# A change to a kernel

A Trainium2 kernel in Tile. Each change is traced through the code before it is run; then its result is given, and at the end why.

## The inputs

From the reference program:

~~~python
D_MODEL = 1024
BATCH = 1
SEQ = 2048
DEPTH = 1
CTX_LEN = 256
GRID_W = 64
D_INNER = 2 * D_MODEL
W_POOL = D_INNER // 2
W_SSD = D_INNER - W_POOL
POOL_WINDOWS = (2, 4, 8, 16)
N_POOL_GROUPS = len(POOL_WINDOWS)
POOL_GROUP_W = W_POOL // N_POOL_GROUPS
SSD_HEADDIM = 64
SSD_HEADS = W_SSD // SSD_HEADDIM
SSD_GROUPS = 4
SSD_HEADS_PER_GROUP = SSD_HEADS // SSD_GROUPS
D_STATE = 128
D_CONV = 4
CONV_LEFT = D_CONV // 2
CHUNK = 128
N_DIR = 2
GN = SSD_GROUPS * D_STATE
CONV_DIM = W_SSD + 2 * GN
OFF_POOL_Z = W_POOL
OFF_SSD_Z = 2 * W_POOL
OFF_XBC = 2 * W_POOL + W_SSD
OFF_DT = OFF_XBC + CONV_DIM
PROJ_DIM = OFF_DT + N_DIR * SSD_HEADS
EPS = 1e-6
kernel_name = "hybrid_pool_ssd_prefix_dit_block"
_first_inputs = setup_inputs
_narrow_inputs = setup_inputs
~~~

The reference program's inputs, by name, type and shape:

~~~text
x: float32 [1, 2048, 1024]
c: float32 [1, 1024]
ctx: float32 [1, 256, 1024]
c_ctx: float32 [1024]
norm_w: float32 [1, 1024]
w_ada: float32 [1, 1024, 3072]
b_ada: float32 [1, 3072]
w_in: float32 [1, 1024, 5152]
conv_w: float32 [1, 4, 2048]
conv_b: float32 [1, 2048]
a_log: float32 [1, 2, 16]
dt_bias: float32 [1, 2, 16]
d_skip: float32 [1, 16]
ssd_norm_w: float32 [1, 1024]
pool_w: float32 [1, 4, 256, 256]
pool_scale: float32 [1, 1024]
w_out: float32 [1, 2048, 1024]
final_norm_w: float32 [1024]
~~~

## The kernel

This version passes the check below. Parts that the changes do not touch are left out, as marked.

~~~python
from contextlib import ExitStack
import concourse.bass as bass
import concourse.tile as tile
from concourse import mybir
from concourse.masks import make_identity
from concourse._compat import with_exitstack
F32 = mybir.dt.float32
F32R = mybir.dt.float32r
AF = mybir.ActivationFunctionType
ALU = mybir.AluOpType
PSUM = bass.MemoryType.PSUM
DRAM = bass.MemoryType.DRAM
EPS = 1e-6
T = 2048
NCH = 16
NC2 = 18
WINDOWS = (2, 4, 8, 16)
@with_exitstack
def hybrid_block(ctx, tc, d, out):
    nc = tc.nc
    P = 128
    cpool = ctx.enter_context(tc.tile_pool(name="cpool", bufs=1))
    hmp = ctx.enter_context(tc.tile_pool(name="hmp", bufs=4))
    psum = ctx.enter_context(tc.tile_pool(name="psum", bufs=4, space=PSUM))
    drp = ctx.enter_context(tc.tile_pool(name="drp", bufs=1, space=DRAM))
    def slot(name, shape, dt):
        return hmp.tile(shape, dt, tag="slot", name=name)
    def pp(name):
        return psum.tile([P, 512], F32, tag="pp", name=name)
    def aux(name):
        return psum.tile([P, 512], F32, tag="aux", name=name)
    def const(name, shape, src=None, dt=F32, pool=None):
        t = (pool or cpool).tile(shape, dt, tag=name, bufs=1, name=name)
        if src is not None:
            nc.sync.dma_start(t, src)
        return t
    def dram(name, shape):
        return drp.tile(shape, F32, tag=name, name=name)
    def mm(o, l, r, start, stop):
        nc.tensor.matmul(o, l, r, start=start, stop=stop)
    s_xt = dram("s_xt", [NC2 * P, 1024])
# ... lines 42 to 54 left out
    rpool = rstack.enter_context(tc.tile_pool(name="rawp", bufs=2, side="right"))
    wpool = wstack.enter_context(tc.tile_pool(name="wpool", bufs=2, side="right"))
    dstack = ExitStack()
    dp = dstack.enter_context(tc.tile_pool(name="dtp", bufs=1, side="right"))
    cstack = ExitStack()
    cp = cstack.enter_context(tc.tile_pool(name="convp", bufs=3, side="right"))
    start = ExitStack()
    sp = start.enter_context(tc.tile_pool(name="startp", bufs=2))
    ccol = const("ccol", [P, 8, 2], d["ccol"])
    ident = const("ident", [P, P])
    make_identity(nc, ident)
    ones = sp.tile([P, P], F32, tag="ones", bufs=1, name="ones")
# ... lines 67 to 73 left out
    srow = sp.tile([P, 8, 32], F32, tag="srow", bufs=1, name="srow")
    nc.gpsimd.memset(srow, 0.0)
    def exp_table(after):
        with tc.issue_after(after.ins):
            nc.scalar.preload_act_table_set("natural_log_exp_and_others")
    exp_table(nc.scalar.activation(scol, ccol, AF.Silu))
    nc.vector.tensor_copy(srow[:, :, 0:2], scol)
    def rsqrt(pool, ms, n, nm):
        v = pool.tile([P, n], F32, tag="rv", name=f"rv{nm}")
        t = pool.tile([P, 2, n], F32, tag="rt", name=f"rt{nm}")
        *_, r = logrsqrt(pool, ms, v, t, n, nm, nc.vector)
        return r
    def logrsqrt(pool, ms, v, t, n, nm, eng):
        r = pool.tile([P, n], F32, tag="rr", name=f"rr{nm}")
# ... lines 88 to 95 left out
        nc.scalar.activation(r, r, AF.Exp, scale=-0.5)
# ... lines 97 to 103 left out
        eng.tensor_tensor(r, r, v, op=ALU.mult)
        yield r
    def diag(r, n, nm):
        dg = cp.tile([P, 512], F32, tag="cacc", name=f"dg{nm}")[:, 0:n * P]
        for j in range(n):
            nc.scalar.activation(dg[:, j * P:(j + 1) * P], ident, AF.Copy, scale=r[:, j:j + 1])
        return dg
    def ada_rows(ps, wa, k):
        for j in range(4):
            nc.tensor.matmul(ps[32 * j:32 * j + 32, :], srow[:, k, :], wa[:, j * 512:(j + 1) * 512],
                             start=k == 0, stop=k == 7, tile_position=(0, 32 * j), skip_group_check=True)
    class Tokens:
        def __init__(s, h, n, src, who, nm, raw=None, share=6):
            s.share = share
            s.h, s.n, s.src, s.who, s.nm, s.whole = h, n, src, who, nm, raw
        def load(s):
            nc.sync.dma_start(s.whole, s.src)
        def raw(s, k):
            if s.whole is not None:
                return s.whole[:, k, :]
            if k % 2 == 0:
                s.piece = rpool.tile([P, 2, s.n], F32, tag="wraw", name=f"raw_{s.nm}_{k}")
                nc.sync.dma_start(s.piece, s.src[:, k:k + 2, :])
            return s.piece[:, k % 2, :]
        def square(s, k):
            eng, first = (nc.gpsimd, 0) if k < s.share else (nc.vector, s.share)
            start = k == first
            sq = sp.tile([P, s.n], F32, tag=f"sqa{first > 0}" if start else "sq", bufs=1 if start else 2,
                         name=f"sq_{s.nm}_{k}")
            s.last = nc.scalar.activation(sq, s.raw(k), AF.Square, scale=1.0 / 32.0)
            if start:
                s.acc[first] = sq
            else:
                eng.tensor_tensor(s.acc[first], s.acc[first], sq, op=ALU.add)
        def squares(s):
            s.acc = {}
            order = (6, 7, 0, 1, 2, 3, 4, 5) if s.share == 6 else (4, 5, 0, 1, 6, 7, 2, 3)
            for k in order:
                s.square(k)
                yield
            nc.vector.tensor_tensor(s.acc[0], s.acc[0], s.acc[s.share], op=ALU.add)
        def mean(s):
            s.ms = aux(f"ms_{s.nm}")
            nt = s.n // P
            for j in range(nt):
                mm(s.ms[:, j:j + 1], s.acc[0][:, j * P:(j + 1) * P], ones[:, 0:1], True, True)
            v = sp.tile([P, nt], F32, tag="rv", name=f"rv{s.nm}")
            t = sp.tile([P, 2, nt], F32, tag="rt", name=f"rt{s.nm}")
            for r in logrsqrt(sp, s.ms[:, 0:nt], v, t, nt, s.nm, nc.vector if s.nm in ("c", "l0") else nc.gpsimd):
                yield
            s.dg = diag(r, nt, s.nm)
        def spread(s):
            s.pr = aux(f"rstd_{s.nm}")
            mm(s.pr[:, 0:s.n], ones, s.dg, True, True)
        def modulate(s):
            w = slice(s.who, s.who + 1)
            tts = []
            for k in range(10):
                if k < 8:
                    tt = sp.tile([P, s.n], F32, tag="tt", bufs=3, name=f"tt_{s.nm}_{k}")
# ... lines 164 to 171 left out
    def raw_weights(src, nm):
        raw = rpool.tile([P, 8, P], F32, tag="wraw", name=f"wraw_{nm}")
        nc.sync.dma_start(raw, src)
        return raw
    def split_weights(raw, nm, eng=nc.gpsimd):
        w = wpool.tile([P, 2, 8, P], F32R, tag="w", name=f"w_{nm}")
        nc.scalar.copy(w[:, 0], raw)
        eng.tensor_tensor(w[:, 1], raw, w[:, 0].bitcast(F32), op=ALU.subtract)
        return w
    def weights(src, nm):
        return split_weights(raw_weights(src, nm), nm)
    def project(ps, w, hm, between=None):
        for k in range(8):
            if between:
                between()
            mm(ps, w[:, 0, k, :], hm[:, 0, k, :], k == 0, False)
            mm(ps, w[:, 0, k, :], hm[:, 1, k, :], False, False)
            mm(ps, w[:, 1, k, :], hm[:, 0, k, :], False, k == 7)
    def project_dt(hm, n, c0, nm):
        ps = pp(f"pdt_{nm}")
        for k in range(8):
            mm(ps[:, 0:n], wd[:, k, :], hm[:, 0, k, :], k == 0, False)
            mm(ps[:, 0:n], wd[:, k, :], hm[:, 1, k, :], False, k == 7)
        yield
        dtc = sp.tile([64, 512], F32, tag="sq", name=f"dtc_{nm}")
        nc.scalar.copy(dtc[:, 0:n], ps[0:64, 0:n])
        yield
        pt = aux(f"pt_{nm}")
        for i in range(n // P):
            mm(pt[:, i * 32:(i + 1) * 32], dtc[:, i * P:(i + 1) * P], eye2, True, True)
        yield
        nc.vector.tensor_copy(dt_raw[:, c0:c0 + n // P, :].rearrange("p c h -> p (c h)"), pt[:, 0:n // 4])
    def conv_store(acc, u, ct, c0, n):
        if ct < 12:
            nc.vector.transpose(u[:, 0:n], acc)
            dst, col = (s_xt, ct * P) if ct < 8 else (s_bt, (ct - 8) * P)
            dst = dst[c0 * P:c0 * P + n, :].rearrange("(b j) c -> j b c", j=32)
            for a in range(4):
                nc.sync.dma_start(dst[:, :, col + 32 * a:col + 32 * a + 32],
                                  u[32 * a:32 * a + 32, 0:n].rearrange("j (b i) -> j b i", i=32))
        if ct >= 8:
            g, j = (ct - 8) % 4, (ct - 8) // 4
            nc.scalar.dma_start(s_bc[c0:c0 + n // P, g, :, j, :].rearrange("c p t -> p c t"),
                                acc.rearrange("p (c t) -> p c t", t=P))
    def conv(u, n, ct, c0):
        acc = cp.tile([P, 512], F32, tag="cacc", name=f"cacc_{ct}_{c0}")[:, 0:n]
        nc.scalar.activation(acc, u[:, 0:n], AF.Identity, scale=conv_w[:, ct, 0:1], bias=conv_b[:, ct:ct + 1])
        for k in range(1, 4):
            nc.vector.scalar_tensor_tensor(acc, u[:, k:k + n], conv_w[:, ct, k:k + 1], acc,
                                           op0=ALU.mult, op1=ALU.add)
        nc.scalar.activation(acc, acc, AF.Silu)
        conv_store(acc, u, ct, c0, n)
    class Columns:
        def __init__(s, ct):
            s.ct, s.u, s.ready, s.ps = ct, None, [], {}
        def spill(s, ps, c0, n):
            u = cp.tile([P, 516], F32, tag="u", bufs=5, name=f"us{s.ct}_{c0}")[:, 0:n]
            nc.scalar.copy(u, ps[:, 0:n])
            nc.sync.dma_start(s_raw[s.ct, :, c0:c0 + n], u)
        def recall(s, b):
            u = cp.tile([P, 516], F32, tag="u", bufs=5, name=f"ur{s.ct}_{b}")
            n = 256 if b == 4 else 512
            lo, hi = (0 if b in (0, 4) else 2), (0 if b in (3, 4) else 1)
            if not lo:
                nc.gpsimd.memset(u[:, 0:2], 0.0)
            if not hi:
                nc.gpsimd.memset(u[:, n + 2:n + 3], 0.0)
            nc.sync.dma_start(u[:, 2 - lo:n + 2 + hi], s_raw[s.ct, :, 512 * b - lo:512 * b + n + hi])
            conv(u, n, s.ct, 4 * b)
        def context(s):
            s.pc = pp(f"pc{s.ct}")
            project(s.pc[:, 0:256], s.w, hc)
        def context_out(s):
            u = cp.tile([P, 516], F32, tag="u", bufs=5, name=f"uc{s.ct}")
            nc.gpsimd.memset(u[:, 0:2], 0.0)
            nc.gpsimd.memset(u[:, 258:260], 0.0)
            nc.scalar.copy(u[:, 2:258], s.pc[:, 0:256])
            s.ready.append((u, 256, s.ct, 16))
        def block(s, b):
            s.ps[b] = pp(f"px{s.ct}_{b}")
            project(s.ps[b], s.w, hm[b])
        def block_out(s, b):
            u = cp.tile([P, 516], F32, tag="u", bufs=5, name=f"u{s.ct}_{b}")
            nc.scalar.copy(u[:, 2:514], s.ps[b])
            if b == 0:
                nc.gpsimd.memset(u[:, 0:2], 0.0)
            else:
                nc.gpsimd.tensor_copy(u[:, 0:2], s.u[:, 512:514])
                nc.gpsimd.tensor_copy(s.u[:, 514:515], u[:, 2:3])
                s.ready.append((s.u, 512, s.ct, 4 * (b - 1)))
            if b == 3:
                nc.gpsimd.memset(u[:, 514:515], 0.0)
                s.ready.append((u, 512, s.ct, 12))
            s.u = u
        def conv(s):
            while s.ready:
                conv(*s.ready.pop(0))
    hc = dp.tile([P, 2, 8, 256], F32R, tag="hc", name="hc")
    dt_raw = const("dt_raw", [P, NC2, 32], pool=dp)
    wd = sp.tile([P, 8, P], F32R, tag="wd", bufs=1, name="wd")
    ctxt = Tokens(hc, 256, d["ctxT"], 1, "c", wpool.tile([P, 8, 256], F32, tag="w", name="xc"))
# ... lines 273 to 275 left out
    def latent(b, raw=None):
        tok.append(Tokens(None, 512, d["xT"][b], 0, f"l{b}", raw, (4, 4, 6, 6)[b]))
        if raw is not None:
            tok[b].load()
    def latent_slot(b):
        tok[b].h = slot(f"hm{b}", [P, 2, 8, 512], F32R)
        hm.append(tok[b].h)
    xs = slot("xs", [P, 2, 8, 512], F32)
    maps_wl = [cp.tile([P, 516], F32, tag="u", bufs=5, name=f"wl{g}")[:, 0:512].rearrange("p (a b) -> p a b", a=2)
               for g in range(4)]
    def map_input(g):
        src = cu[:, 2048 * g:2048 * g + 2048] if g < 2 else xs[:, 1, 4 * g - 8:4 * g - 4].rearrange("p a b -> p (a b)")
        return src.rearrange("p (a b) -> p a b", a=2)
    def map_result(g):
        return cu[:, 2048 * (g ^ 2):2048 * (g ^ 2) + 2048].rearrange("p (k t) -> p k t", k=8)
    def map_load(g):
        nc.sync.dma_start(maps_wl[g], d["pool_w"][g])
        nc.sync.dma_start(map_input(g), d["w_uT"][g])
    def pool_map(g):
        for k in range(8):
            ps = pp(f"pw{g}_{k}")
            for a in range(2):
                mm(ps[:, 0:256], map_input(g)[:, a, k * P:(k + 1) * P], maps_wl[g][:, a, :], a == 0, a == 1)
            nc.scalar.copy(map_result(g)[:, k, :], ps[:, 0:256])
    def map_store(g):
        for a in range(2):
            nc.sync.dma_start(s_wp[2 * g + a], map_result(g)[:, :, a * P:(a + 1) * P])
    def load_ada(k):
        nc.sync.dma_start(ada[k // 4][:, k % 4, :], d["w_ada"][k * P:(k + 1) * P, 0:2048])
    cols = [Columns(ct) for ct in range(16)]
    map_load(0)
    latent(0, xs[:, 0])
    ctxt.load()
    map_load(1)
    norm_w = const("norm_w", [P, 8], d["norm_w"], pool=dp)
# ... lines 311 to 319 left out
    draw = cp.tile([P, 516], F32, tag="u", bufs=5, name="draw")[:, 0:256].rearrange("p (k h) -> p k h", k=8)
# ... lines 321 to 326 left out
    conv_b = const("conv_b", [P, 16], d["conv_b"], pool=dp)
    dtb_row = const("dtb_row", [P, 32], d["dt_bias"].broadcast_to([P, 32]), pool=dp)
    a_row = const("a_row", [P, 32], d["a_log"].broadcast_to([P, 32]), pool=dp)
    nc.vector.memset(wd.bitcast(F32), 0.0)
    pm = pp("pm")
    pool_map(0)
    squares = tok[0].squares()
    for _ in range(4):
        next(squares)
    def rows(*ks):
        for k in ks:
            ada_rows(pm, ada[k // 4][:, k % 4, :], k)
    for _ in squares:
        pass
    chain = tok[0].mean()
    next(chain)
    for _ in ctxt.squares():
        pass
    for _ in chain:
        pass
    pool_map(1)
    tok[0].spread()
    rows(0, 1)
    for _ in ctxt.mean():
# ... lines 351 to 356 left out
    rows(4, 5)
    ctxt.spread()
    cols[0].w = split_weights(raws[0], "x0")
    rows(6, 7)
    pmc = aux("pmc")
    mrow = sp.tile([P, 512], F32, tag="tt", bufs=3, name="mrow")
    nc.vector.tensor_copy(mrow, pm)
    for i in range(4):
        nc.tensor.transpose(pmc[:, i * P:(i + 1) * P], mrow[:, i * P:(i + 1) * P], ident)
    nc.vector.tensor_tensor(mod.rearrange("p (j i) w -> p j i w", i=4),
                            pmc.rearrange("p (i j w) -> p j i w", i=4, j=4)[:, :, :, 0:2],
                            b_mod.rearrange("p (j i) -> p j i", i=4).unsqueeze(3).broadcast_to([P, 4, 4, 2]),
                            op=ALU.add)
    nc.vector.scalar_tensor_tensor(acol, mod[:, 8:16, :], 1.0,
                                   norm_w.unsqueeze(2).broadcast_to([P, 8, 2]),
                                   op0=ALU.add, op1=ALU.mult)
    cols[1].w = split_weights(raws[1], "x1")
# ... lines 374 to 387 left out
    def ahead(*blocks):
        for b in blocks:
            yield from tok[b].squares()
            yield from tok[b].mean()
            tok[b].spread()
    for b in range(4):
        if b > 0:
# ... lines 395 to 418 left out
    tabs = ctx.enter_context(tc.tile_pool(name="tabs", bufs=1))
# ... lines 420 to 426 left out
    af_t = const("af_t", n4, pool=tabs)
    ee_t = const("ee_t", n4, pool=tabs)
    dec_t = const("dec_t", n4, pool=tabs)
    nrb_t = const("nrb_t", [P, NCH, 16], pool=tabs)
    def dt_tables():
        nc.vector.tensor_tensor(
            dt_t.rearrange("p d c h -> p c d h"), dt_raw.rearrange("p c (d h) -> p c d h", h=16),
            dtb_row.rearrange("p (d h) -> p d h", h=16).unsqueeze(1).broadcast_to([P, NC2, 2, 16]), op=ALU.add)
        u, z, q = ee_t, dec_t, af_t
        nc.vector.scalar_tensor_tensor(u, dt_t, -1.0, dt_t, op0=ALU.mult, op1=ALU.max)
        yield
        nc.scalar.activation(u, u, AF.Exp, scale=-1.0)
        nc.scalar.activation(a_row, a_row, AF.Exp)
        yield
        nc.vector.tensor_scalar(z, u, 2.0, None, op0=ALU.add)
# ... lines 442 to 449 left out
        nc.vector.scalar_tensor_tensor(dt_t, dt_t, 0.0, q, op0=ALU.max, op1=ALU.add)
        adt = ee_t
        nc.vector.tensor_scalar(a_row, a_row, -1.0, None, op0=ALU.mult)
        nc.vector.tensor_tensor(
            adt, dt_t, a_row.rearrange("p (d h) -> p d h", h=16).unsqueeze(2).broadcast_to(n4), op=ALU.mult)
        for s, tri in ((0, triU), (1, triL)):
            ps = aux(f"cum{s}")
            mm(ps[:, 0:288], tri, adt[:, s].rearrange("p c h -> p (c h)"), True, True)
            nc.vector.tensor_copy(af_t[:, s].rearrange("p c h -> p (c h)"), ps[:, 0:288])
        nc.sync.dma_start(s_af, af_t)
        nc.sync.dma_start(dec_t[:, 0], s_af[127:128, 0].broadcast_to([P, NC2, 16]))
        nc.sync.dma_start(dec_t[:, 1], s_af[0:1, 1].broadcast_to([P, NC2, 16]))
        nc.vector.tensor_scalar(nrb_t, af_t[:, 1, 0:NCH, :], -1.0, None, op0=ALU.mult)
        yield
        nc.scalar.activation(ee_t, af_t, AF.Exp)
        nc.scalar.activation(dec_t, dec_t, AF.Exp)
        for s in range(2):
            for a in range(2):
                pt = aux(f"rowt{s}{a}")
                nc.tensor.transpose(
                    pt[:, 0:P], af_t[:, s, 8 * a:8 * a + 8, :].rearrange("p c h -> p (c h)"), ident)
                rt = cp.tile([P, 516], F32, tag="u", bufs=5, name=f"rt{s}{a}")
                rt = rt[:, 0:P]
# ... lines 473 to 475 left out
    gp = gstack.enter_context(tc.tile_pool(name="gatep", bufs=1))
    gacc = gp.tile([P, 1024], F32, tag="gacc", name="gacc")
    def gate_row(k):
        wg = rpool.tile([P, 1024], F32, tag="wraw", name=f"wg{k}")
# ... lines 480 to 484 left out
        if k == 7:
            brow = rpool.tile([1, 1024], F32, tag="wraw", name="brow")
            nc.sync.dma_start(brow, d["b_g"])
            nc.vector.tensor_tensor(gacc[0:1, :], gacc[0:1, :], brow, op=ALU.add)
            for j in range(2):
                gb = aux(f"gb{j}")
                mm(gb, allone, gacc[:, 512 * j:512 * j + 512], True, True)
                nc.scalar.copy(gacc[:, 512 * j:512 * j + 512], gb)
    def prep(k):
        hi, lo = room[:, k % 2, 0, :], room[:, k % 2, 1, :]
        raw = lo.bitcast(F32)
        nc.sync.dma_start(raw, d["w_out"][k * P:(k + 1) * P, :])
        leave()
        nc.vector.scalar_tensor_tensor(raw, raw, rowscale[:, k:k + 1], gacc, op0=ALU.mult, op1=ALU.mult)
        nc.scalar.copy(hi, raw)
        nc.gpsimd.tensor_tensor(lo, raw, hi.bitcast(F32), op=ALU.subtract)
        done.append((s_wo[k], room[:, k % 2]))
    done = []
    def leave():
        for dst, w in done:
            nc.sync.dma_start(dst, w.bitcast(F32))
        done.clear()
# ... lines 507 to 509 left out
    for ct in range(2, 16):
# ... lines 511 to 518 left out
        elif ct == 12:
            room = dp.tile([P, 2, 8, 256], F32R, tag="hc", name="wos")
# ... lines 521 to 536 left out
    tabs2 = ctx.enter_context(tc.tile_pool(name="tabs2", bufs=1))
    dskip = const("dskip", [P, 16], d["d_skip"].broadcast_to([P, 16]), pool=tabs2)
    mcol = const("mcol", [P, 1], pool=tabs2)
    nc.vector.memset(mcol, 1.0 / 256.0)
    hst = const("hst", [P, 4, 256], pool=tabs2)
    def h4(t):
        return t.rearrange("p (h q) -> p h q", q=64)
    def decb(s, c, g):
        return dec_t[:, s, c, 4 * g:4 * g + 4].unsqueeze(2).broadcast_to([P, 4, 64])
    def sweep(bp):
        items = [(c, g) for g in range(4) for c in (16, 17)]
        items += [(c, g) for c in range(NCH - 1, -1, -1) for g in range(4)]
        hb, s0, held = {}, {}, []
        w_t = const("w_t", n4, pool=bp)
        for s, l in ((0, 127), (1, 0)):
            nc.sync.dma_start(w_t[:, s], s_af[l:l + 1, s].broadcast_to([P, NC2, 16]))
        nc.vector.tensor_tensor(w_t, w_t, af_t, op=ALU.subtract)
        yield
        with tc.issue_after(silus[-1].ins):
            nc.scalar.activation(w_t, w_t, AF.Exp)
        nc.vector.tensor_tensor(w_t, w_t, dt_t, op=ALU.mult)
        def fetch(c, g):
            xt = bp.tile([P, 256], F32, tag="xt", bufs=3, name=f"xt{c}_{g}")
            nc.sync.dma_start(xt, s_xt[c * P:c * P + P, 256 * g:256 * g + 256])
            bl = bp.tile([P, P], F32, tag="bl", bufs=3, name=f"bl{c}_{g}")
            nc.sync.dma_start(bl, s_bt[c * P:c * P + P, P * g:P * g + P])
            return xt, bl
        def first(c, g, xt, bl):
            bt = bp.tile([P, 2, P], F32R, tag="bt", name=f"bt{c}_{g}")
            nc.scalar.copy(bt[:, 0], bl)
            nc.vector.tensor_tensor(bt[:, 1], bl, bt[:, 0].bitcast(F32), op=ALU.subtract)
            xw = bp.tile([P, 2, 4, 64], F32, tag="xw", name=f"xw{c}_{g}")
            for s in range(2):
                nc.vector.tensor_tensor(
                    xw[:, s], h4(xt),
                    w_t[:, s, c, 4 * g:4 * g + 4].unsqueeze(2).broadcast_to([P, 4, 64]), op=ALU.mult)
            xw = xw.rearrange("p s h q -> p (s h q)")
            xh = bp.tile([P, 512], F32R, tag="xh", name=f"xh{c}_{g}")
            nc.scalar.copy(xh, xw)
            xr = bp.tile([P, 512], F32R, tag="xr", name=f"xr{c}_{g}")
            nc.gpsimd.tensor_tensor(xr, xw, xh.bitcast(F32), op=ALU.subtract)
            tk = bp.tile([P, 2, 256], F32, tag="tk", bufs=3, name=f"tkw{c}_{g}") if c < NCH else None
            if c < NCH:
                nc.gpsimd.tensor_tensor(h4(tk[:, 0, :]), h4(xt),
                                        dskip[:, 4 * g:4 * g + 4].unsqueeze(2).broadcast_to([P, 4, 64]), op=ALU.mult)
            return tk, bt, xh, xr
        def second(c, g, tk, bt, xh, xr):
            ps = aux(f"st{c}_{g}")
            mm(ps, bt[:, 0], xh, True, False)
            mm(ps, bt[:, 1], xh, False, False)
            mm(ps, bt[:, 0], xr, False, True)
            if c == 16:
                s0[g] = bp.tile([P, 512], F32, tag="xw", name=f"s0_{g}")
                nc.scalar.copy(s0[g], ps)
                return
            if c == 17:
                nc.vector.tensor_tensor(h4(hst[:, g]), h4(s0[g][:, 0:256]), decb(0, 17, g), op=ALU.mult)
                nc.vector.tensor_tensor(hst[:, g], hst[:, g], ps[:, 0:256], op=ALU.add)
                hb[g] = bp.tile([P, 256], F32, tag="hb", bufs=5, name=f"hb_{g}")
                nc.vector.tensor_tensor(h4(hb[g]), h4(ps[:, 256:512]), decb(1, 16, g), op=ALU.mult)
                nc.vector.tensor_tensor(hb[g], hb[g], s0[g][:, 256:512], op=ALU.add)
                return
            nc.scalar.copy(tk[:, 1, :], ps[:, 0:256])
            nc.scalar.dma_start(s_tok[c, g, :, 0:2, :], tk)
            nc.sync.dma_start(s_tok[c, g, :, 2, :], hb[g])
            if c > 0:
                nh = bp.tile([P, 256], F32, tag="hb", bufs=5, name=f"hb{c}_{g}")
# ... lines 604 to 606 left out
        fetched = [fetch(*items[0])]
        for k, it in enumerate(items):
            if k + 1 < len(items):
                fetched.append(fetch(*items[k + 1]))
# ... lines 611 to 616 left out
    def z_product(w, j, b, between=None):
        ps = pp(f"pz{j}_{b}")
        project(ps, w, hm[b], between)
        return ps
    def z_gate(t, ps, j, b):
        silu = nc.scalar.activation(t, ps, AF.Silu)
        nc.scalar.dma_start(s_bc[4 * b:4 * b + 4, j // 2, :, 2 + j % 2, :].rearrange("c p t -> p c t"),
                            t.rearrange("p (c t) -> p c t", t=P))
        return silu
    def z_block(ep, w, j, b, between=None):
        t = ep.tile([P, 512], F32, tag="ev", name=f"z{j}_{b}")
        return z_gate(t, z_product(w, j, b, between), j, b)
    with tc.tile_pool(name="sweepp", bufs=2) as bp, tc.tile_pool(name="evp", bufs=3) as ep:
# ... lines 630 to 632 left out
        def between():
            count[0] += 1
            if count[0] * len_sweep >= len_between * taken[0]:
                taken[0] += 1
                next(sw, None)
        upper = (2, 3)
        for j in range(8):
# ... lines 640 to 644 left out
            for src, dst, fn in ((d["w_zp"][j], s_zp, AF.Silu), (s_wp[j], s_v, AF.Copy)):
                w = weights(src, f"p{j}_{fn}")
                for i, b in enumerate(upper):
                    t = ep.tile([P, 512], F32, tag="ev", name=f"e{j}_{b}_{fn}")
# ... lines 649 to 655 left out
    ep = estack.enter_context(tc.tile_pool(name="evq", bufs=2, side="right"))
    lower = (0, 1)
    order = (6, 7, 4, 5, 2, 3, 0, 1)
    sources = []
    for i, j in enumerate(order):
        if i < 4:
            sources.append((d["w_z"][i], f"z{i}"))
# ... lines 663 to 665 left out
    def following():
        w = ahead.pop(0)
        if sources:
            ahead.append(weights(*sources.pop(0)))
        return w
    def box_pair(xp, j, inv):
        win = WINDOWS[j // 2]
        hw = win // 2
        va = xp.tile([P, 48, 64], F32, tag="va", bufs=2, name=f"va{j}")
        nc.gpsimd.memset(va[:, 0:hw, :], 0.0)
        nc.gpsimd.memset(va[:, 32 + hw:32 + win, :], 0.0)
        vf = va[:, hw:hw + 32, :]
        nc.sync.dma_start(vf[:, 16:32, :].rearrange("p r q -> p (r q)"), s_v[j])
# ... lines 679 to 683 left out
        zt = xp.tile([P, T], F32, tag="zt", name=f"zt{j}")
# ... lines 685 to 690 left out
        bufs = [bx[:, 0:3072], bx[:, 3072:6144]]
        cur = va
        n, step, which = 32 + win, 1, 0
        while step < win:
# ... lines 695 to 697 left out
            else:
                cw = 64 + win
                full = bufs[which][:, 0:32 * cw].rearrange("p (r q) -> p r q", q=cw)
                nc.gpsimd.memset(full[:, :, 0:hw], 0.0)
                nc.gpsimd.memset(full[:, :, 64 + hw:cw], 0.0)
                dst = full[:, :, hw:hw + 64]
                n = 32
# ... lines 705 to 725 left out
    wout = [slot("wout0", [P, 4, 2, 1024], F32R)]
    def prepare(k):
        nc.sync.dma_start(wout[k // 4][:, k % 4].bitcast(F32), s_wo[k])
    with tc.tile_pool(name="boxp", bufs=1) as xp:
        for i, j in enumerate(order):
            if j % 2 == 0:
                inv = bx[:, 6144:8192]
                nc.sync.dma_start(inv, d["inv"][j // 2:j // 2 + 1].broadcast_to([P, T]))
            if i < 4:
                w = following()
# ... lines 736 to 738 left out
            if i >= 4:
                prepare(i - 4)
    class Step:
        def __init__(s, c, g):
            s.c, s.g, s.nm, s.hs = c, g, f"{c}_{g}", slice(4 * g, 4 * g + 4)
        def load(s):
            c, g, nm, hs = s.c, s.g, s.nm, s.hs
            s.bc = lp.tile([P, 4, P], F32, tag="bc", bufs=3, name=f"bc{nm}")
            nc.sync.dma_start(s.bc, s_bc[c, g])
            s.e1 = lp.tile([P, 4, P], F32, tag="e1", name=f"e1{nm}")
            nc.sync.dma_start(s.e1, s_rows[0:1, c, hs, :].broadcast_to([P, 4, P]))
            s.e2 = lp.tile([P, 4, P], F32, tag="e2", name=f"e2{nm}")
            nc.sync.dma_start(s.e2, s_rows[1:2, c, hs, :].broadcast_to([P, 4, P]))
            s.tk = lp.tile([P, 2, 256], F32, tag="tk", bufs=3, name=f"tk{nm}")
            nc.sync.dma_start(s.tk[:, 0, :], s_xt[c * P:c * P + P, 256 * g:256 * g + 256])
            nc.sync.dma_start(s.tk[:, 1, :], s_tok[c, g, :, 0, :])
            s.st = lp.tile([P, 2, 256], F32, tag="st", name=f"st{nm}")
            nc.sync.dma_start(s.st, s_tok[c, g, :, 1:3, :])
        def load_pool(s):
            s.yl = yp_.tile([P, 2, P], F32, tag="yl", name=f"yl{s.nm}")
            nc.sync.dma_start(s.yl, s_yp[s.c, :, 2 * s.g:2 * s.g + 2, :])
        def exponents(s):
            for h in range(4):
                i = 4 * s.g + h
                nc.vector.scalar_tensor_tensor(s.e1[:, h, :], s.e1[:, h, :], af_t[:, 0, s.c, i:i + 1], s.e2[:, h, :],
                                               op0=ALU.subtract, op1=ALU.min)
        def shift(s):
            for h in range(4):
                nc.scalar.activation(s.e2[:, h, :], s.e2[:, h, :], AF.Identity,
                                     bias=nrb_t[:, s.c, 4 * s.g + h:4 * s.g + h + 1])
        def scores(s):
            s.pc = aux(f"cb{s.nm}")
            mm(s.pc[:, 0:P], s.bc[:, 0, :], s.bc[:, 1, :], True, True)
        def carried(s):
            g = s.g
            s.po = aux(f"yo{s.nm}")
            mm(s.po[:, 0:256], s.bc[:, 1, :], hst[:, g], True, True)
            mm(s.po[:, 256:512], s.bc[:, 1, :], s.st[:, 1, :], True, True)
        def mask(s):
            s.cbl = mp.tile([P, 2, P], F32, tag="cbl", bufs=1, name=f"cbl{s.nm}")
            nc.vector.tensor_tensor(s.cbl[:, 0, :], s.pc[:, 0:P], triU, op=ALU.mult)
            nc.vector.tensor_tensor(s.cbl[:, 1, :], s.pc[:, 0:P], triL, op=ALU.mult)
        def steps_mix(s):
            s.m = mp.tile([P, 4, P], F32, tag="m", name=f"m{s.nm}")
            for h in range(4):
                i = 4 * s.g + h
                nc.scalar.activation(s.m[:, h, :], s.cbl[:, 0, :], AF.Copy, scale=dt_t[:, 0, s.c, i:i + 1])
        def decay(s):
            nc.scalar.activation(s.e1, s.e1, AF.Exp)
        def mix(s):
            for h in range(4):
                i = 4 * s.g + h
                nc.vector.scalar_tensor_tensor(s.m[:, h, :], s.cbl[:, 1, :], dt_t[:, 1, s.c, i:i + 1], s.m[:, h, :],
                                               op0=ALU.mult, op1=ALU.add)
        def mix2(s):
            nc.vector.tensor_tensor(s.m, s.m, s.e1, op=ALU.mult)
        def from_states(s):
            c, hs, nm = s.c, s.hs, s.nm
            s.yt = mp.tile([P, 2, 256], F32, tag="yt", name=f"yt{nm}")
            nc.vector.tensor_tensor(s.yt.rearrange("p s (h q) -> p s h q", q=64),
                                    s.po.rearrange("p (s h q) -> p s h q", s=2, q=64),
                                    ee_t[:, :, c, hs].unsqueeze(3).broadcast_to([P, 2, 4, 64]), op=ALU.mult)
        def state(s):
            c, g = s.c, s.g
            if c < NCH - 1:
                nc.gpsimd.tensor_tensor(h4(hst[:, g]), h4(hst[:, g]), decb(0, c, g), op=ALU.mult)
                nc.gpsimd.tensor_tensor(hst[:, g], hst[:, g], s.st[:, 0, :], op=ALU.add)
        def split_hi(s, src, pool, tag, bufs):
            y = pool.tile([P, 2, 2, P], F32R, tag=tag, bufs=bufs, name=f"{tag}{s.nm}")
            nc.scalar.copy(y[:, 0], src)
            return y
        def split_lo(s, src, y):
            nc.gpsimd.tensor_tensor(y[:, 1], src, y[:, 0].bitcast(F32), op=ALU.subtract)
        def pool_hi(s):
            s.yp = s.split_hi(s.yl, kp if s.g % 2 else yp_, "yp", 1)
        def pool_lo(s):
            s.split_lo(s.yl, s.yp)
        def outputs(s):
            s.py = aux(f"y{s.nm}")
            for a in range(2):
                for k, src in enumerate((s.tk[:, 1, :], s.yt[:, 0, :], s.yt[:, 1, :])):
                    nc.tensor.matmul(s.py[:, a * P:(a + 1) * P], src[:, a * P:(a + 1) * P], ident,
                                     start=(a, k) == (0, 0), stop=False, is_transpose=True, skip_group_check=True)
            for a in range(2):
                o = s.py[:, a * P:(a + 1) * P]
                for i in range(2):
                    h = 2 * a + i
                    nc.tensor.matmul(o[64 * i:64 * i + 64, :], s.tk[:, 0, 64 * h:64 * h + 64], s.m[:, h, :],
                                     start=False, stop=True, skip_group_check=True)
        def gate(s):
            nm = s.nm
            s.yg = mp.tile([P, 2, P], F32, tag="yg", name=f"yg{nm}")
            nc.vector.tensor_tensor(s.yg, s.py[:, 0:256].rearrange("p (a t) -> p a t", a=2), s.bc[:, 2:4, :],
                                    op=ALU.mult)
        def squares(s):
            nm = s.nm
            s.sq = (dec_t, af_t)[s.g % 2][:, 1, 0:NCH, :].rearrange("p (a c) h -> p a (c h)", a=2)
            nc.scalar.activation(s.sq, s.yg, AF.Square)
        def square_sum(s):
            s.v = s.sq[:, 0, :]
            nc.vector.tensor_tensor(s.v, s.v, s.sq[:, 1, :], op=ALU.add)
        def norm_mm(s):
            s.pn = aux(f"n{s.nm}")
            mm(s.pn[:, P:P + 1], s.v, mcol, True, True)
        def norm1(s):
            v = kp.tile([P, 1], F32, tag="rv", name=f"rv{s.nm}")
            t = kp.tile([P, 2, 1], F32, tag="rt", name=f"rt{s.nm}")
            s.rs = logrsqrt(kp, s.pn[:, P:P + 1], v, t, 1, s.nm, nc.vector)
            next(s.rs)
        def norm2(s, _):
            s.r = next(s.rs)
        def diag(s):
            s.dg = kp.tile([P, P], F32, tag="dg", name=f"dg{s.nm}")
            nc.scalar.activation(s.dg, ident, AF.Copy, scale=s.r)
        def spread(s):
            mm(s.pn[:, 0:P], allone, s.dg, True, True)
        def scale(s):
            nc.vector.tensor_tensor(s.yg, s.yg, s.pn[:, 0:P].unsqueeze(1).broadcast_to([P, 2, P]), op=ALU.mult)
        def ssd_hi(s):
            s.ys = s.split_hi(s.yg, kp, "ys", 2)
        def ssd_lo(s):
            s.split_lo(s.yg, s.ys)
        def out(s, half, i):
            outproj(s, half, i)
    pos, xrs, stats_, held = {}, {}, {}, []
    def outproj(s, half, i):
        c, g = s.c, s.g
        if (half, g, i) == (0, 0, 0):
            pos[c] = [pp(f"po{c}_{j}") for j in range(2)]
        y = s.ys if half else s.yp
        js = [slice(512 * j, 512 * j + 512) for j in range(2)]
        def rows(y, g, i, j):
            wo = wout[2 * half + g // 2][:, 2 * (g % 2) + i]
            mm(pos[c][j], y[:, 0, i, :], wo[:, 0, js[j]], (half, g, i) == (0, 0, 0), False)
            mm(pos[c][j], y[:, 0, i, :], wo[:, 1, js[j]], False, False)
            mm(pos[c][j], y[:, 1, i, :], wo[:, 0, js[j]], False, (half, g, i) == (1, 3, 1))
        if c < NCH - 1 or half == 0 or g < 2:
            for j in range(2):
# ... lines 877 to 886 left out
    def residual(c, j, m):
        xr, po, w = xrs[c], pos[c], 1024 // m
        js, k = slice(w * j, w * j + w), w * j % 512
        nc.vector.tensor_tensor(xr[:, js], xr[:, js], po[w * j // 512][:, k:k + w], op=ALU.add)
    def squared(c, j, m):
        po, w = pos[c], 1024 // m
        if j == 0:
            stats_[c] = wp2.tile([P, 4], F32, tag="st", name=f"st{c}")[:, 0:m]
        k = w * j % 512
        nc.scalar.activation(po[w * j // 512][:, k:k + w], xrs[c][:, w * j:w * j + w], AF.Square, scale=1.0 / 32.0,
                             accum_out=stats_[c][:, j:j + 1])
    def final(c):
# ... lines 899 to 906 left out
        v = wp2.tile([P, 1], F32, tag="rv", name=f"rvf{c}")
        t = wp2.tile([P, 2, 1], F32, tag="rt", name=f"rtf{c}")
# ... lines 909 to 925 left out
    lp = ctx.enter_context(tc.tile_pool(name="loadp", bufs=2))
    mp = ctx.enter_context(tc.tile_pool(name="mixp", bufs=2))
    wout.append(slot("wout1", [P, 4, 2, 1024], F32R))
    done = set()
    def do(i, *what):
        if 0 <= i < n and (i, what) not in done:
            done.add((i, what))
            getattr(steps[i], what[0])(*what[1:])
    for i in (4, 5):
        w = following()
        for b in lower:
            z_block(ep, w, i, b)
        if i == 4:
            prepare(i)
    estack.close()
    yp_ = ctx.enter_context(tc.tile_pool(name="poolp", bufs=2))
    ws = [following() for _ in range(2)]
    def z_tail(ps, j, b):
        t = lp.tile([P, 4, P], F32, tag="e2", name=f"z{j}_{b}")
        return z_gate(t.rearrange("p c t -> p (c t)"), ps, j, b)
    ORDER = (
        ("f1", 0, None),
        ("norm1", 1, ('norm1',)),
        ("out00", 2, ('out', 0, 0)),
        ("f5", 0, None),
        ("mix2", 0, ('mix2',)),
        ("ln", 1, ('norm2', 0)),
        ("f6", 0, None),
        ("shift", -1, ('shift',)),
        ("from_states", 0, ('from_states',)),
        ("radd", 1, ('norm2', 1)),
        ("f8", 0, None),
        ("scores", -1, ('scores',)),
        ("rexp", 1, ('norm2', 2)),
        ("ssd_lo", 2, ('ssd_lo',)),
        ("newt", 1, ('norm2', 3)),
        ("diag", 1, ('diag',)),
        ("f0", 0, None),
        ("out10", 3, ('out', 1, 0)),
        ("state", 0, ('state',)),
        ("mask", -1, ('mask',)),
        ("outputs", 0, ('outputs',)),
        ("exponents", -1, ('exponents',)),
        ("steps_mix", -1, ('steps_mix',)),
        ("out01", 2, ('out', 0, 1)),
        ("decay", -1, ('decay',)),
        ("carried", -1, ('carried',)),
        ("f2", 0, None),
        ("pool_hi", 0, ('pool_hi',)),
        ("gate", 0, ('gate',)),
        ("mix", -1, ('mix',)),
        ("f4", 0, None),
        ("rb", 1, ('spread',)),
        ("scale", 1, ('scale',)),
        ("squares", 0, ('squares',)),
        ("square_sum", 0, ('square_sum',)),
        ("out11", 3, ('out', 1, 1)),
        ("f3", 0, None),
        ("f7", 0, None),
        ("norm_mm", 0, ('norm_mm',)),
        ("f9", 0, None),
        ("ssd_hi", 1, ('ssd_hi',)),
        ("pool_lo", 0, ('pool_lo',)),
    )
    ends = []
    def advance(e):
        e[1] = next(e[0], None)
        if e[1] is None:
            ends.remove(e)
    def logs():
        nc.scalar.preload_act_table_set("natural_log_exp_and_others")
    zps = {}
    def z(j, b):
        zps[j, b] = z_product(ws[j - 6], j, b)
    def zg(j, b):
        z_tail(zps[j, b], j, b)
    def work():
        nonlocal kp
        wstack.close()
        kp = ctx.enter_context(tc.tile_pool(name="workp", bufs=2))
    def more():
        wout.append(slot(f"wout{len(wout)}", [P, 4, 2, 1024], F32R))
    kp = None
    other = {f.__name__: f for f in (prepare, z, zg, logs, work, more)}
    RAMP = """
    0:load prepare/5 1:load 0:scores 0:carried 0:shift 0:mask 0:exponents 1:shift 0:steps_mix
    logs 0:decay z/6/0 1:scores 1:carried zg/6/0 z/7/0 0:mix 0:from_states prepare/6
    0:mix2 1:mask 1:exponents 2:load 1:steps_mix 1:decay zg/7/0 2:scores 2:carried more
    1:from_states 1:mix 0:outputs z/6/1 prepare/7 0:load_pool
    0:gate 2:mask 1:mix2 prepare/8 1:load_pool 0:squares 2:shift
    2:steps_mix 0:square_sum 2:exponents 1:outputs 0:norm_mm z/7/1 more work zg/6/1
    0:state 3:load 2:from_states 1:gate 0:pool_hi 1:squares zg/7/1 logs 0:norm1
    1:square_sum 0:norm2/0 1:pool_hi 2:decay 2:mix 0:pool_lo 1:pool_lo 3:scores 1:norm_mm 0:out/0/0
    0:out/0/1 1:norm1 0:norm2/1 0:norm2/2 0:norm2/3 0:diag 0:spread 2:mix2 3:mask 2:outputs 1:out/0/0 0:scale 3:carried 1:out/0/1
    0:ssd_hi 3:shift 2:state 0:ssd_lo 1:state 2:gate 3:steps_mix 2:squares 2:square_sum 3:exponents 2:norm_mm
    1:norm2/0
    """
    with tc.manual_schedule():
        for p in RAMP.split():
            i, *what = p.split(":")
            name, *args = (what or [i])[0].split("/")
            args = [int(x) for x in args]
            if what:
                do(int(i), name, *args)
            else:
                other[name](*args)
    for k in range(9, 16):
        prepare(k)
    rstack.close()
    wp2 = ctx.enter_context(tc.tile_pool(name="outp", bufs=2, side="right"))
    fw = wp2.tile([P, 1024], F32, tag="fw", bufs=1, name="fw")
    nc.sync.dma_start(fw, d["final_norm_w"].broadcast_to([P, 1024]))
    with tc.manual_schedule():
        for t in range(-1, n + 12):
            do(t + 1, "load")
            do(t, "load_pool")
            c, k = divmod(t - 6, 4)
            if k == 0 and 0 <= c < NCH:
                xrs[c] = wp2.tile([P, 1024], F32, tag="xr", name=f"xr{c}")
                nc.sync.dma_start(xrs[c], d["x"][c * P:(c + 1) * P, :])
            for name, lag, what in ORDER:
                i = t - lag
                if what:
                    do(i, *what)
                for e in ends:
                    if e[1] == name:
                        advance(e)
                        break
                if what == ("out", 1, 1) and 0 <= i < n and steps[i].g == 3:
                    ends.append([final(steps[i].c), None])
                    advance(ends[-1])
        assert not ends
def kernel(**inputs):
    import numpy as np
# ... lines 1060 to 1063 left out
    def col(a, n):
        return a.reshape(n, 128).T
    def wtiles(w):
        return w.reshape(8, 128, -1, 128).transpose(2, 1, 0, 3)
# ... lines 1068 to 1070 left out
        def count(n):
            t = np.arange(n)
            return np.clip(t + win - win // 2, 0, n) - np.clip(t - win // 2, 0, n)
# ... lines 1074 to 1101 left out
    }
    nc = bacc.Bacc("TRN2", target_bir_lowering=False, num_devices=1)
    feed, aps = {}, {}
    for k, a in arrays.items():
        a = np.ascontiguousarray(a)
        feed[f"in_{k}_dram"] = a
        aps[k] = nc.dram_tensor(f"in_{k}_dram", a.shape, mybir.dt.from_np(a.dtype), kind="ExternalInput").ap()
    out = nc.dram_tensor("out_0_dram", (1, 2048, 1024), F32, kind="ExternalOutput").ap()
    with tile.TileContext(nc, schedule_with_timeline_sim=True) as tc:
        hybrid_block(tc, aps, out)
    r = run_bass_kernel_spmd(nc, [feed], core_ids=[0])
    return r.results[0]["out_0_dram"]
~~~

## The check

Each version is built for the chip and then run in the instruction-level simulator with its race detector on. The run must end, and the outputs must be finite and agree with the reference within bounds. A version can fail by a data race, a semaphore race, a deadlock, NaN or inf, wrong values, a read of memory that it has not written, or a refusal by the build. The simulator fills memory that was never written with NaN and refuses most reads of bytes that still belong to an earlier tile. Tile gives a tile its slot at its first write; tiles of one tag take their slots in the order in which the code first writes them, while other ready work may be reordered; a deadlock over slots is found when the kernel is built.

## Change 1, to the kernel above

~~~diff
--- before.py
+++ after.py
@@ -762,6 +762,10 @@
                 i = 4 * s.g + h
                 nc.vector.scalar_tensor_tensor(s.e1[:, h, :], s.e1[:, h, :], af_t[:, 0, s.c, i:i + 1], s.e2[:, h, :],
                                                op0=ALU.subtract, op1=ALU.min)
+        def ends(s):
+            s.cw = mp.tile([P, 2, 4, P], F32, tag="cw", bufs=1, name=f"cw{s.nm}")
+            nc.scalar.activation(s.cw[:, 0], s.e1, AF.Exp)
+            nc.scalar.activation(s.cw[:, 1], s.e2, AF.Exp)
         def shift(s):
             for h in range(4):
                 nc.scalar.activation(s.e2[:, h, :], s.e2[:, h, :], AF.Identity,
@@ -769,11 +773,6 @@
         def scores(s):
             s.pc = aux(f"cb{s.nm}")
             mm(s.pc[:, 0:P], s.bc[:, 0, :], s.bc[:, 1, :], True, True)
-        def carried(s):
-            g = s.g
-            s.po = aux(f"yo{s.nm}")
-            mm(s.po[:, 0:256], s.bc[:, 1, :], hst[:, g], True, True)
-            mm(s.po[:, 256:512], s.bc[:, 1, :], s.st[:, 1, :], True, True)
         def mask(s):
             s.cbl = mp.tile([P, 2, P], F32, tag="cbl", bufs=1, name=f"cbl{s.nm}")
             nc.vector.tensor_tensor(s.cbl[:, 0, :], s.pc[:, 0:P], triU, op=ALU.mult)
@@ -793,11 +792,8 @@
         def mix2(s):
             nc.vector.tensor_tensor(s.m, s.m, s.e1, op=ALU.mult)
         def from_states(s):
-            c, hs, nm = s.c, s.hs, s.nm
-            s.yt = mp.tile([P, 2, 256], F32, tag="yt", name=f"yt{nm}")
-            nc.vector.tensor_tensor(s.yt.rearrange("p s (h q) -> p s h q", q=64),
-                                    s.po.rearrange("p (s h q) -> p s h q", s=2, q=64),
-                                    ee_t[:, :, c, hs].unsqueeze(3).broadcast_to([P, 2, 4, 64]), op=ALU.mult)
+            for k, eng in enumerate((nc.vector, nc.gpsimd)):
+                eng.tensor_tensor(s.cw[:, k], s.cw[:, k], s.bc[:, 1:2, :].broadcast_to([P, 4, P]), op=ALU.mult)
         def state(s):
             c, g = s.c, s.g
             if c < NCH - 1:
@@ -816,15 +812,16 @@
         def outputs(s):
             s.py = aux(f"y{s.nm}")
             for a in range(2):
-                for k, src in enumerate((s.tk[:, 1, :], s.yt[:, 0, :], s.yt[:, 1, :])):
-                    nc.tensor.matmul(s.py[:, a * P:(a + 1) * P], src[:, a * P:(a + 1) * P], ident,
-                                     start=(a, k) == (0, 0), stop=False, is_transpose=True, skip_group_check=True)
+                nc.tensor.matmul(s.py[:, a * P:(a + 1) * P], s.tk[:, 1, a * P:(a + 1) * P], ident,
+                                 start=a == 0, stop=False, is_transpose=True, skip_group_check=True)
             for a in range(2):
                 o = s.py[:, a * P:(a + 1) * P]
-                for i in range(2):
-                    h = 2 * a + i
-                    nc.tensor.matmul(o[64 * i:64 * i + 64, :], s.tk[:, 0, 64 * h:64 * h + 64], s.m[:, h, :],
-                                     start=False, stop=True, skip_group_check=True)
+                for k, (x, y) in enumerate(((hst[:, s.g], s.cw[:, 0]), (s.st[:, 1, :], s.cw[:, 1]),
+                                            (s.tk[:, 0, :], s.m))):
+                    for i in range(2):
+                        h = 2 * a + i
+                        nc.tensor.matmul(o[64 * i:64 * i + 64, :], x[:, 64 * h:64 * h + 64], y[:, h, :],
+                                         start=False, stop=k == 2, skip_group_check=True)
         def gate(s):
             nm = s.nm
             s.yg = mp.tile([P, 2, P], F32, tag="yg", name=f"yg{nm}")
@@ -951,7 +948,6 @@
         ("mix2", 0, ('mix2',)),
         ("ln", 1, ('norm2', 0)),
         ("f6", 0, None),
-        ("shift", -1, ('shift',)),
         ("from_states", 0, ('from_states',)),
         ("radd", 1, ('norm2', 1)),
         ("f8", 0, None),
@@ -962,23 +958,24 @@
         ("diag", 1, ('diag',)),
         ("f0", 0, None),
         ("out10", 3, ('out', 1, 0)),
-        ("state", 0, ('state',)),
         ("mask", -1, ('mask',)),
         ("outputs", 0, ('outputs',)),
-        ("exponents", -1, ('exponents',)),
+        ("state", 0, ('state',)),
         ("steps_mix", -1, ('steps_mix',)),
         ("out01", 2, ('out', 0, 1)),
-        ("decay", -1, ('decay',)),
-        ("carried", -1, ('carried',)),
+        ("ends", -1, ('ends',)),
+        ("gate", 0, ('gate',)),
+        ("mix", -1, ('mix',)),
+        ("squares", 0, ('squares',)),
+        ("square_sum", 0, ('square_sum',)),
+        ("shift", -1, ('shift',)),
         ("f2", 0, None),
         ("pool_hi", 0, ('pool_hi',)),
-        ("gate", 0, ('gate',)),
-        ("mix", -1, ('mix',)),
+        ("exponents", -1, ('exponents',)),
         ("f4", 0, None),
         ("rb", 1, ('spread',)),
         ("scale", 1, ('scale',)),
-        ("squares", 0, ('squares',)),
-        ("square_sum", 0, ('square_sum',)),
+        ("decay", -1, ('decay',)),
         ("out11", 3, ('out', 1, 1)),
         ("f3", 0, None),
         ("f7", 0, None),
@@ -1008,17 +1005,17 @@
     kp = None
     other = {f.__name__: f for f in (prepare, z, zg, logs, work, more)}
     RAMP = """
-    0:load prepare/5 1:load 0:scores 0:carried 0:shift 0:mask 0:exponents 1:shift 0:steps_mix
-    logs 0:decay z/6/0 1:scores 1:carried zg/6/0 z/7/0 0:mix 0:from_states prepare/6
-    0:mix2 1:mask 1:exponents 2:load 1:steps_mix 1:decay zg/7/0 2:scores 2:carried more
-    1:from_states 1:mix 0:outputs z/6/1 prepare/7 0:load_pool
-    0:gate 2:mask 1:mix2 prepare/8 1:load_pool 0:squares 2:shift
-    2:steps_mix 0:square_sum 2:exponents 1:outputs 0:norm_mm z/7/1 more work zg/6/1
-    0:state 3:load 2:from_states 1:gate 0:pool_hi 1:squares zg/7/1 logs 0:norm1
+    0:load prepare/5 1:load 0:scores 0:ends 0:shift 0:mask 0:exponents 0:steps_mix
+    logs 0:decay z/6/0 1:scores zg/6/0 z/7/0 0:mix 0:from_states prepare/6
+    0:mix2 1:mask 2:load zg/7/0 2:scores more
+    0:outputs 0:state 0:load_pool 1:steps_mix 1:ends 0:gate 1:shift 1:exponents 1:decay 1:mix 1:from_states
+    z/6/1 prepare/7 1:mix2 0:squares prepare/8 1:load_pool
+    0:square_sum 1:outputs 1:state 0:norm_mm z/7/1 more work 2:mask 2:steps_mix 2:ends
+    1:gate 3:load 2:shift 2:exponents 2:from_states 0:pool_hi 1:squares 0:norm1
     1:square_sum 0:norm2/0 1:pool_hi 2:decay 2:mix 0:pool_lo 1:pool_lo 3:scores 1:norm_mm 0:out/0/0
-    0:out/0/1 1:norm1 0:norm2/1 0:norm2/2 0:norm2/3 0:diag 0:spread 2:mix2 3:mask 2:outputs 1:out/0/0 0:scale 3:carried 1:out/0/1
-    0:ssd_hi 3:shift 2:state 0:ssd_lo 1:state 2:gate 3:steps_mix 2:squares 2:square_sum 3:exponents 2:norm_mm
-    1:norm2/0
+    0:out/0/1 1:norm1 0:norm2/1 0:norm2/2 0:norm2/3 0:diag 0:spread 2:mix2 3:mask 2:outputs 2:state 1:out/0/0 0:scale 1:out/0/1
+    0:ssd_hi 3:steps_mix 3:ends 0:ssd_lo 2:gate 3:shift 2:squares 2:square_sum 3:exponents zg/6/1 zg/7/1 2:norm_mm
+    logs 1:norm2/0
     """
     with tc.manual_schedule():
         for p in RAMP.split():
~~~

### Trace

1. The diff, in order.
- New `ends`: tag `cw` in `mp`, bufs=1, shape [128, 2, 4, 128] F32. ScalarE takes Exp of `s.e1` and `s.e2`.
- `carried` removed: one `aux` bank and two matmuls per step go.
- `from_states`: `yt` removed. VectorE and GpSimd multiply the halves of `cw` by `s.bc[:, 1:2, :]`.
- `outputs`: two transposes instead of six, then twelve matmuls over `hst`, `s.st[:, 1]` and `s.tk[:, 0]`.
- `ORDER`: `shift`, `exponents` and `decay` later, `ends` added, `state` after `outputs`; `gate`, `mix`, `squares` and `square_sum` earlier.
- `RAMP`: the same moves, plus `1:shift` and `1:exponents` after `2:load` and `zg/7/0`, and `zg/6/1` and `zg/7/1` near the end.

2. Space. `cw` takes 2*4*128*4 = 4096 bytes in one slot. `yt` took 2*256*4 = 2048 bytes in two slots, 4096 bytes. The growth of `mp` is 0 bytes.

3. Algebra. The old output for t was C·state times `ee_t` = exp(`af_t`) at (t, h). The new one scales C by exp of the row tables before the contraction over the state dimension, which is equal if `s_rows` holds `af_t` transposed. `rt` comes from a transpose of `af_t`; its store is left out. The old `exponents` subtracts `af_t[:, 0]` from `e1`, and `shift` adds `nrb_t` = -`af_t[:, 1]` to `e2`, so both were raw cumulative rows. The pairing (`hst`, `cw[:, 0]`) and (`st[:, 1]`, `cw[:, 1]`) matches the two halves of the old `po`. The values agree.

4. Does `ends` read the rows before they are rewritten? `ORDER` has `ends`, `shift`, `exponents`, `decay`, all at lag -1. `RAMP` has `0:ends 0:shift ... 0:exponents`, `1:ends 0:gate 1:shift 1:exponents`, `2:ends` before `2:shift`, and `3:ends` before `3:shift`. The raw rows are read each time.

5. `cw` with one slot. Step 0 ends with `0:outputs` before `1:ends`; `1:outputs` is before `2:ends`; `2:outputs` before `3:ends`. In the loop, trip t runs `outputs` of t before `ends` of t+1. `from_states` of t runs earlier in trip t. The single slot closes.

6. `hst`. `outputs` of (c, g) must read it before `state` of (c, g). `RAMP` gives `0:outputs 0:state`, `1:outputs 1:state`, `2:outputs 2:state`; `ORDER` also has `outputs` first. The next write of the same g is four steps on.

7. PSUM bits. The transpose at a=0 has start set and clears the bank's bits; at a=1 it finds them clear and overwrites. The Trainium skill, page PSUM, says an fp32 transpose sets the bits, so the matmuls that follow with start=False add. Outputs of 64 partitions by 128 columns at offsets 0 and 64 stay in one bank. The contraction runs over 128 partitions on every operand. Legal.

8. Engine rules. GpSimd touches `cw[:, 1]` and `s.bc`, both SBUF. The Exp inputs are SBUF tiles. No GpSimd operand is in PSUM.

9. PSUM slots. `zg/6/1` and `zg/7/1` now come after `0:out/0/0`. At that point `pp` holds z6_1, z7_1 and the two tiles of `pos[0]`, four of four, since z6_0 and z7_0 are read by their silus. For `aux`, at `0:outputs` the live ones are cb1 (if not yet masked), cb2 and y0, within four. Both fit, provided the earlier silus run.

10. That proviso needs the slots of tag `e2` in `lp`, which has bufs=2. `z_tail` also takes this tag: `t = lp.tile([P, 4, P], F32, tag="e2", ...)`. First writes in the new `RAMP` are: e2_0 (`0:load`), e2_1 (`1:load`), z6_0 (`zg/6/0`), e2_2 (`2:load`), z7_0 (`zg/7/0`), e2_3 (`3:load`), z6_1, z7_1.
- e2_0 takes slot A, e2_1 slot B.
- z6_0 waits for e2_0. Its last readers are `0:ends`, `0:shift`, `0:exponents`, all earlier in the list. It gets A.
- e2_2 waits for z6_0's store, `nc.scalar.dma_start` in `z_gate`, also earlier. It gets A, because B still belongs to e2_1.
- z7_0 needs A or B. A holds e2_2, last read by `2:exponents`. B holds e2_1, last read by `1:exponents`.

11. Where are those readers? The printed line is `0:mix2 1:mask 2:load zg/7/0 2:scores more`, and only the next has `1:ends 0:gate 1:shift 1:exponents`. `1:shift` is four ScalarE activations on `s.e2`; `1:exponents` on VectorE waits for them. The silu of `zg/7/0` is itself a ScalarE activation and stands ahead of `1:ends` and `1:shift`.

12. Was this also so before? The old list had `1:shift` on the first line and `1:exponents` before `2:load ... zg/7/0`, so e2_1 was released by earlier work. The change alone moves both readers behind the silu.

13. Can the order bend? The list runs inside `with tc.manual_schedule():`, which by its name keeps the written order on each engine. The Trainium skill states that the ScalarE queue is strict FIFO (page PSUM). With that order, z7_0's silu waits for e2_1's release, the release waits for `1:exponents`, that waits for `1:shift`, and `1:shift` stands behind the silu on ScalarE. This is a closed cycle. If the scheduler could take ready ScalarE work past a blocked first write, `1:shift` would run and the cycle would open; the printed code does not show which.

14. Are there other waits of this form? `st` of step 2 waits for `0:outputs` and `0:state`, which are on TensorE and GpSimd. `2:scores` needs only `bc` of step 2, which `load` fetches first, in a third slot. `e1` of step 2 waits for `0:mix2`, earlier. `3:load` takes z7_0's or e1_1's slots after `1:mix2`. These are waits across engines on earlier or unblocked work, so none closes a loop.

15. Later trips. In trip t=3, `load` of 4 needs e2 slots freed by z6_1, z7_1 and `3:exponents`, all in the ramp. `decay` of 3 runs in trip 2, before `mix2` of 3. The steady loop has no z tiles and is sound.

16. Weighing. Values, banks, space and `cw` reuse hold. The one fault is the `e2` slot cycle at `zg/7/0`, met while the build allocates slots. It is certain if the manual order is kept per engine, and nothing else would fail first. The forecast is a deadlock found at the build.

Verdict before the run: it deadlocks (chance of passing: 23 in 100).

### Result

The version deadlocked.

~~~text
DeadlockException: Deadlock detected!
Tile z7_0_9059 (needed by I-9060, InstActivation from kernel.py::622) is waiting for a slot of tag 'e2' of pool 'loadp' (bufs=2); all of that tag's slots are held by e20_1_8952, e20_2_9052.
Tile wout3_9185 (needed by I-9347, InstDMACopy from kernel.py::728) is waiting for a slot of tag 'slot' of pool 'hmp' (bufs=4); all of that tag's slots are held by hm1_750, wout0_7490, wout1_8801, wout2_9064.
Tile yl0_2_9359 (needed by I-9360, InstDMACopy from kernel.py::759) is waiting for a slot of tag 'yl' of pool 'poolp' (bufs=2); all of that tag's slots are held by yl0_0_9082, yl0_1_9138.
If the tiles on a line above must be live at the same time, raise bufs= for their tag or give some of them another tag.
  line 1107, in kernel: with tile.TileContext(nc, schedule_with_timeline_sim=True) as tc:
~~~

## Trying a fix

Steps 10 to 13 found it. The message's z7_0 is the tile of `zg/7/0`; its holders e20_1 and e20_2 are the `s.e2` of steps 1 and 2. The silu can come after `1:exponents`, yet before `3:load`, which reads its stored gate from `s_bc`.

~~~diff
--- before.py
+++ after.py
@@ -1008,6 +1008,6 @@
     0:load prepare/5 1:load 0:scores 0:ends 0:shift 0:mask 0:exponents 0:steps_mix
     logs 0:decay z/6/0 1:scores zg/6/0 z/7/0 0:mix 0:from_states prepare/6
-    0:mix2 1:mask 2:load zg/7/0 2:scores more
-    0:outputs 0:state 0:load_pool 1:steps_mix 1:ends 0:gate 1:shift 1:exponents 1:decay 1:mix 1:from_states
+    0:mix2 1:mask 2:load 2:scores more
+    0:outputs 0:state 0:load_pool 1:steps_mix 1:ends 0:gate 1:shift 1:exponents 1:decay zg/7/0 1:mix 1:from_states
     z/6/1 prepare/7 1:mix2 0:squares prepare/8 1:load_pool
     0:square_sum 1:outputs 1:state 0:norm_mm z/7/1 more work 2:mask 2:steps_mix 2:ends
~~~

After `1:exponents` the slot of e2_1 is free, so the silu of z7_0 can start, and e2_3 follows once a slot is released. z6_1 and z7_1 come after `3:exponents`. The pz7_0 bank is held longer, but with pz6_1 and pz7_1 only three of four `pp` slots are live, and it is read before `pos[0]`. The wout3 and yl0_2 waits look like consequences. What remains is a fault in the left-out `final` or in the new accumulation. Chance of passing: 85 in 100.

The patched version passed the check.

The run confirms the move of `zg/7/0` and bears out that the other two waits were consequences; the patched version was not run on a chip. The patch cures the fault and keeps all of change 1. It gives up the early place of the silu, now behind ScalarE work of step 1. The cycle at `zg/7/0` holds only while `e2` keeps two slots. No other printed place needs mending.

## Why change 1 failed

A tile's first write waits for a slot of its tag, and under `tc.manual_schedule()` the written order stands on each engine. So no use that must end before the slot is free may stand behind the waiting write on its engine, or depend on that write or on work behind it. Before the change, `1:shift` on the first ramp line and `1:exponents` ahead of `zg/7/0` kept to this.

On a chip. The build stops while the instructions are being ordered, so no program exists and nothing reaches a chip.

The trace in hindsight. Steps 10 to 13 decided it: two `e2` slots, five first writes, and all three readers of step 1's tile written after the silu. Recounted: `cw` 4096 bytes against 2 × 2048 for `yt`, twelve matmuls, four `pp` tiles at `0:out/0/0`. Step 13 left open whether ready ScalarE work may pass a blocked first write; the result settles that it did not. Step 3's equality rested on the left-out store of `rt`, and the failing version was stopped at the build, so nothing tested it; the patched version, with the same `outputs`, passed.

To carry over. When a hand-ordered list is changed, replay the first writes of every shared tag with its `bufs` count, including tiles that borrow the tag, such as `z_tail` on `e2`. For each new tile, check that no use of the tile it replaces is written later on the new writer's engine, or depends on the new tile or on such later work.
